# Transformer block with several attention branches, cross-attention and routed experts

A Trainium2 kernel in Tile, and a series of changes to it. Each change is traced through the code, then its result is given.

Weights stream from DRAM into the six-slot tag `w`; `split` makes a rounded F32R high part on ScalarE and a remainder on VectorE, and `slab` sums three products per chunk into two `acc` banks. Between these matmuls `pump.step()` advances Python generators, which write the attention heads, the row statistics and each slab's finish into the same instruction stream. `pump.banks` counts the four `att` PSUM banks, and `pump.width` limits how many queued generators are interleaved. Tile derives the semaphores from tile accesses, and a tile's slot returns once all accesses to that tile are done. After the attention stages come the router, 32 experts taken in pairs with 64 slots each, a fallback under `tc.If(full > SL)`, and a final normalisation.

## The inputs

The reference program's inputs, by name, type and shape:

~~~text
x: float32 [1, 256, 2048]
mem: float32 [1, 256, 2048]
positions: int32 [1, 256]
g_mix: float32 [1, 2048]
w_in: float32 [1, 2048, 9752]
cmp_pe_k: float32 [1, 32, 128]
cmp_w1_k: float32 [1, 4096, 128]
cmp_w2_k: float32 [1, 128, 128]
cmp_pe_v: float32 [1, 32, 128]
cmp_w1_v: float32 [1, 4096, 128]
cmp_w2_v: float32 [1, 128, 128]
w_br_nsa: float32 [1, 1024, 2048]
w_br_sb: float32 [1, 1024, 2048]
w_o: float32 [1, 2048, 2048]
g_cross: float32 [1, 2048]
g_mem: float32 [1, 2048]
w_cq: float32 [1, 2048, 512]
w_ck: float32 [1, 2048, 512]
w_cv: float32 [1, 2048, 512]
w_co: float32 [1, 512, 2048]
g_moe: float32 [1, 2048]
w_rg: float32 [1, 2048, 4]
b_rg: float32 [1, 4]
w_re: float32 [1, 2048, 32]
b_re: float32 [1, 32]
w_eg: float32 [1, 4, 8, 2048, 512]
w_eu: float32 [1, 4, 8, 2048, 512]
w_ed: float32 [1, 4, 8, 512, 2048]
g_final: float32 [2048]
~~~

## The kernel

This version passes the check below. Parts that the changes do not touch are left out, as marked.

~~~python
import math
from collections import deque
from contextlib import ExitStack
import numpy as np
import concourse.bass as bass
import concourse.tile as tile
from concourse import mybir
from concourse._compat import with_exitstack
F32 = mybir.dt.float32
F32R = mybir.dt.float32r
BF = mybir.dt.bfloat16
I32 = mybir.dt.int32
AF = mybir.ActivationFunctionType
OP = mybir.AluOpType
AX = mybir.AxisListType
P = 128
D = 2048
T = 256
NEG = -1e30
EPS = 1e-6
SCALE = 128.0 ** -0.5
NE = 32
SL = 64
TWO_PI_PARTS = 6
MANUAL = False
def _pi_parts():
    r, parts = 2.0 * math.pi, []
    for _ in range(TWO_PI_PARTS - 1):
        e = math.floor(math.log2(r)) - 5
        c = math.floor(r / 2.0 ** e) * 2.0 ** e
        parts.append(c)
        r -= c
    parts.append(r)
    return parts
_CST = {}
def _constants():
    p = np.arange(P)[:, None]
    c = np.arange(P)[None, :]
    parts = [
        ("ident", (p == c).astype(np.float32)),
        ("causal", np.where(c > p, NEG, 0.0)),
        ("strict", np.where(p >= c, NEG, 0.0)),
# ... lines 43 to 48 left out
    for i in range(2):
        t = p + i * P
        parts.append((f"cmpb{i}", np.where((blk < 15) & (16 * blk + 31 <= t), 0.0, NEG)))
    parts.append(("vis", np.concatenate([(p >= 31).astype(np.float32), np.ones((P, 1))], 1)))
    parts.append(("iota", np.broadcast_to(np.concatenate([np.arange(SL), np.arange(SL)]), (P, 2 * SL))))
    inv = np.float32(500000.0) ** (-np.arange(16, dtype=np.float32) * np.float32(2.0 / 32))
    parts.append(("inv", np.broadcast_to(inv, (P, 16))))
    s = np.zeros((P, 32))
    s[np.arange(P), np.arange(P) % 32] = 1.0
    parts.append(("fold", s))
    parts.append(("desc", np.broadcast_to(64.0 - np.arange(8), (P, 8))))
    off = 0
    for n, a in parts:
# ... lines 62 to 64 left out
_CST_ARRAY = _constants()
class Pump:
    def __init__(self, banks):
        self.queue, self.active, self.done = deque(), [], set()
        self.banks, self.width = banks, 2
    def add(self, gen, name=None):
        self.queue.append((gen, name))
    def now(self, gen, name=None):
        self.active.insert(0, (gen, name, True))
    def step(self):
        while self.queue and sum(not x[2] for x in self.active) < self.width:
            self.active.append((*self.queue.popleft(), False))
        for it in list(self.active):
            try:
                next(it[0])
            except StopIteration:
                self.active.remove(it)
                self.done.add(it[1])
    def until(self, *names):
        for _ in range(4000):
            if all(n in self.done for n in names):
                return
            self.step()
        raise RuntimeError(f"never done: {names}")
    def wait(self, *names):
        while not all(n in self.done for n in names):
            yield
    def take(self, n=1):
        while self.banks < n:
            yield
        self.banks -= n
    def give(self, n=1):
        self.banks += n
@with_exitstack
def tile_block(ctx: ExitStack, tc: tile.TileContext, A, out, stop=None, dbg=None):
    nc = tc.nc
    mm = nc.tensor.matmul
    V, S = nc.vector, nc.scalar
    manual = ctx.enter_context(ExitStack())
    if MANUAL:
        manual.enter_context(tc.manual_schedule())
    cst = ctx.enter_context(tc.tile_pool(name="cst", bufs=1))
    big = ctx.enter_context(tc.tile_pool(name="big", bufs=22))
    wpool = ctx.enter_context(tc.tile_pool(name="wpool", bufs=6))
    ps = ctx.enter_context(tc.tile_pool(name="ps", bufs=4, space=bass.MemoryType.PSUM))
    sm = ctx.enter_context(tc.tile_pool(name="sm", bufs=4))
    rt = ctx.enter_context(tc.tile_pool(name="rt", bufs=1))
    att_stack, whl_stack = ExitStack(), ExitStack()
    att = att_stack.enter_context(tc.tile_pool(name="att", bufs=2))
    whl = whl_stack.enter_context(tc.tile_pool(name="whl", bufs=2, side="right"))
    pump = Pump(4)
    def a4(shape, dt, name):
        return big.tile(shape, dt, name=name, tag="a4")
    def wload(ap, pool=None):
        t = (pool or wpool).tile(list(ap.shape), F32, name="w", tag="w")
        nc.sync.dma_start(t, ap)
        return t
    def tap(name, ap):
        if dbg is not None and "d_" + name in dbg:
            nc.sync.dma_start(dbg["d_" + name], ap)
    def psum(tag, name="pt"):
        return ps.tile([P, 512], F32, name=name, tag=tag)
    def tok(i):
        return slice(i * P, (i + 1) * P)
    def split(hi, lo, src, scale=None):
        if scale is None:
            S.copy(hi, src)
            V.tensor_tensor(lo, src, hi.bitcast(F32), op=OP.subtract)
        else:
            S.activation(hi, src, AF.Copy, scale=scale)
            V.scalar_tensor_tensor(lo, src, scale, hi.bitcast(F32), op0=OP.mult, op1=OP.subtract)
    gains = cst.tile([P, 4, 16], F32, name="gains")
    ct = cst.tile([P, _CST_ARRAY.shape[1]], F32, name="ct")
    pos_i = cst.tile([P, 2], I32, name="pos_i")
    gw = att.tile([P, 16, 24], F32, name="gw", tag="sba")
    peT = cst.tile([P, 2, 32], F32, name="peT")
    w2 = cst.tile([P, 2, P], F32, name="w2")
    wr = cst.tile([P, 16, 36], F32, name="wr")
    br = cst.tile([P, 36], F32, name="br")
    def load_small():
        nc.sync.dma_start(ct, A["cst"])
        nc.sync.dma_start(pos_i, A["pos"])
        nc.sync.dma_start(peT, A["peT"])
        nc.sync.dma_start(w2, A["w2"])
        nc.sync.dma_start(gw, A["w_g"])
        nc.sync.dma_start(wr, A["w_r"])
        nc.sync.dma_start(br, A["b_r"].to_broadcast([P, 36]))
    def C(n):
        o, w = _CST[n]
        return ct[:, o:o + w]
    ident = C("ident")
    every = range(4)
    order = [A["w_in"][s, q] for s in (0, 1, 4, 2, 3, 5, 6, 7, 8, 9, 10, 11, 12, 13, 14) for q in every]
    order += [A["w_bra"][s, q] for s in every for q in range(2)]
    for s in every:
        order += [A["w_in"][15 + s, q] for q in every] + [A["w_brb"][s, q] for q in range(2)]
    order += [A["w_o"][s, q] for s in every for q in every]
    for n in ("w_cq", "w_ck", "w_cv"):
        order += [A[n][q] for q in every]
    order += [A["w_co"][s] for s in every]
    st = {"used": 0, "split": 0}
    halves, raw = {}, {}
    def split_next():
        n = st["split"]
        if n >= 2 * len(order):
            return
        st["split"] += 1
        c, hh = divmod(n, 2)
        if c not in raw:
            raw[c] = wload(order[c])
        wh = whl.tile([P, 2, 512], F32R, name="wh")
        wl = whl.tile([P, 2, 512], F32R, name="wl")
        split(wh, wl, raw[c][:, 2 * hh:2 * hh + 2])
        halves[n] = (wh, wl)
    def next_half():
        n = st["used"]
        st["used"] += 1
        while st["split"] <= n + 1 and st["split"] < 2 * len(order):
            split_next()
        return halves.pop(n)
    count = [0]
    def slab(nq, L, finish, name, pre=None, steps=1):
        if count[0] >= 2:
            pump.until(f"slab{count[0] - 2}")
        acc = [psum("acc", "acc") for _ in range(2)]
        for q in range(nq):
            if pre:
                pre(q)
            for hh in range(2):
                wh, wl = next_half()
                hi, lo = L[q]
                for jj in range(2):
                    j = 2 * hh + jj
                    first, last = q + j == 0, 4 * q + j == 4 * nq - 1
                    for i in range(2):
                        mm(acc[i], hi[:, j, tok(i)], wh[:, jj], start=first, stop=False)
                        mm(acc[i], hi[:, j, tok(i)], wl[:, jj], start=False, stop=False)
                        mm(acc[i], lo[:, j, tok(i)], wh[:, jj], start=False, stop=last)
                    for _ in range(steps):
                        pump.step()
        me = f"slab{count[0]}"
        count[0] += 1
        def run():
            yield from finish(acc)
            pump.done.add(me)
        pump.now(run(), name)
    def rstd_of(ss, name, keep):
        v = sm.tile([P, 2], F32, name="rv")
        V.tensor_scalar(v, ss, 1.0 / D, EPS, op0=OP.mult, op1=OP.add)
        r = keep.tile([P, 2], F32, name=name)
        S.activation(r, v, AF.Ln)
        S.activation(r, r, AF.Exp, scale=-0.5)
        t = sm.tile([P, 2], F32, name="rt")
        V.tensor_tensor(t, r, r, op=OP.mult)
        V.tensor_tensor(t, t, v, op=OP.mult)
        V.tensor_scalar(t, t, -0.5, 1.5, op0=OP.mult, op1=OP.add)
        V.tensor_tensor(r, r, t, op=OP.mult)
        return r
    def row_stats(tiles, name, res, key):
        ss = sm.tile([P, 2, 2], F32, name="ss")
        for h in range(2):
            tiles.append(wload(A[key][h]))
            yield
            for i in range(2):
                junk = att.tile([P, 1024], BF, name="junk", bufs=1)
                S.activation(junk, tiles[h][:, i], AF.Square, accum_out=ss[:, i, h:h + 1])
                yield
        s2 = sm.tile([P, 2], F32, name="s2")
        V.tensor_reduce(out=s2, in_=ss, axis=AX.X, op=OP.add)
        yield
        res[name] = rstd_of(s2, name, cst)
    R = {}
    identb = cst.tile([P, P], BF, name="identb")
    causb = cst.tile([P, P], BF, name="causb")
    strb = cst.tile([P, P], BF, name="strb")
    cmpb = cst.tile([P, 2, 16], BF, name="cmpb")
    cosx = cst.tile([P, 2, 32], F32, name="cosx")
    sinx = cst.tile([P, 2, 32], F32, name="sinx")
    def tables():
        V.tensor_copy(identb, ident)
        V.tensor_copy(causb, C("causal"))
        V.tensor_copy(strb, C("strict"))
        for i in range(2):
            V.tensor_copy(cmpb[:, i], C(f"cmpb{i}"))
        yield
        pos_f = sm.tile([P, 2], F32, name="pos_f")
        V.tensor_copy(pos_f, pos_i)
        ang = sm.tile([P, 2, 16], F32, name="ang")
        for i in range(2):
            V.tensor_scalar(ang[:, i], C("inv"), pos_f[:, i:i + 1], None, op0=OP.mult)
        yield
        nrot = sm.tile([P, 2, 16], F32, name="nrot")
        V.tensor_scalar(nrot, ang, 1.0 / (2.0 * math.pi), None, op0=OP.mult)
        V.tensor_scalar(nrot, nrot, 12582912.0, 12582912.0, op0=OP.add, op1=OP.subtract)
        for c in _pi_parts():
            V.scalar_tensor_tensor(ang, nrot, -float(c), ang, op0=OP.mult, op1=OP.add)
            yield
        V.tensor_scalar(ang, ang, 3.1415925, -3.1415925, op0=OP.min, op1=OP.max)
        S.activation(sinx[:, :, 16:32], ang, AF.Sin)
        V.tensor_scalar(sinx[:, :, 0:16], sinx[:, :, 16:32], -1.0, None, op0=OP.mult)
        S.activation(ang, ang, AF.Abs)
        V.tensor_scalar(ang, ang, -1.0, math.pi / 2, op0=OP.mult, op1=OP.add)
        S.activation(cosx[:, :, 0:16], ang, AF.Sin)
        V.tensor_copy(cosx[:, :, 16:32], cosx[:, :, 0:16])
    def scales():
        yield from row_stats(R["x_rows"], "rx", R, "x_nat")
        R["rxs"] = cst.tile([P, 2], F32, name="rxs")
        V.tensor_scalar(R["rxs"], R["rx"], SCALE, None, op0=OP.mult)
        R["nrx"] = cst.tile([P, 2], F32, name="nrx")
        V.tensor_scalar(R["nrx"], R["rx"], -1.0, None, op0=OP.mult)
    def natural(acc, scale, n=512):
        nat = att.tile([P, 512], F32, name="nat")
        S.activation(nat[:, :n], acc, AF.Copy, scale=scale)
        return nat
    def rope(nat, i, nh):
        x = nat[:, :nh * P].rearrange("p (h d) -> p h d", h=nh)
        t1 = att.tile([P, 4, 32], F32, name="rope1")
        t2 = att.tile([P, 4, 32], F32, name="rope2")
        cb = cosx[:, i, None, :].to_broadcast([P, nh, 32])
        V.tensor_tensor(t1[:, :nh], x[:, :, 0:32], cb, op=OP.mult)
        for a, b in ((0, 16), (16, 0)):
            sb = sinx[:, i, None, a:a + 16].to_broadcast([P, nh, 16])
            V.tensor_tensor(t2[:, :nh, a:a + 16], x[:, :, b:b + 16], sb, op=OP.mult)
        V.tensor_tensor(x[:, :, 0:32], t1[:, :nh], t2[:, :nh], op=OP.add)
    def to_T(nat, n, dst, i):
        yield from pump.take()
        tp = psum("att", "tp")
        for x in range(n):
            nc.tensor.transpose(tp[:, tok(x)], nat[:, tok(x)], ident)
        yield
        V.tensor_copy(dst[:, :, tok(i)], tp[:, :n * P].rearrange("p (h t) -> p h t", h=n))
        pump.give()
    kvcT = a4([P, 4, T], F32, "kvcT")
    def fin_kvc(acc):
        yield from pump.wait("scales", "tables")
        for i in range(2):
            nat = natural(acc[i], R["rx"][:, i:i + 1])
            yield
            rope(nat, i, 2)
            yield
            yield from to_T(nat, 4, kvcT, i)
    kcT = cst.tile([P, 2, 16], F32, name="kcT")
    vc = cst.tile([16, 2, P], F32, name="vc")
    def compress():
        hid = []
        for b in range(2):
            xb = a4([P, 32, 32], F32, "xb")
            nc.gpsimd.memset(xb, 0.0)
            yield from pump.wait("kvc")
            for kv in range(2):
                src = kvcT[:, 2 * b + kv].rearrange("p (c l) -> p l c", l=16)
                for a in range(2):
                    V.tensor_tensor(xb[:, 16 * a:16 * a + 16, kv * 16:kv * 16 + 15], src[:, :, a:a + 15],
                                    peT[:, b, 16 * a:16 * a + 16, None].to_broadcast([P, 16, 15]), op=OP.add)
                yield
            yield from pump.take()
            hp = psum("att", "hp")
            for h in range(2):
                w = att.tile([P, 16, P], F32, name="PT1", tag="PT1", bufs=1)
                nc.sync.dma_start(w, A["w1"][b, h])
                for ll in range(16):
                    l = 16 * h + ll
                    j = l % 4
                    mm(hp[32 * j:32 * j + 32, :P], xb[:, l], w[:, ll], start=l < 4, stop=l >= 28)
                yield
            hs = att.tile([P, P], F32, name="hs")
            V.tensor_copy(hs, hp[:, :P])
            yield
            ht = hp[:, P:]
            mm(ht[:, :32], hs, C("fold"), start=True, stop=True)
            yield
            e = sm.tile([P, 32], F32, name="he")
            S.activation(e, ht[:, :32], AF.Exp, scale=-1.0)
            V.tensor_scalar(e, e, 1.0, None, op0=OP.add)
            V.reciprocal(e, e)
            hd = sm.tile([P, 32], F32, name="hd")
            V.tensor_tensor(hd, ht[:, :32], e, op=OP.mult)
            pump.give()
            hid.append(hd)
            yield
        yield from pump.take()
        kp = psum("att", "kp")
        mm(kp[:, :32], w2[:, 0], hid[0], start=True, stop=True)
        V.tensor_copy(kcT.rearrange("p a b -> p (a b)"), kp[:, :32])
        for kv in range(2):
            mm(kp[:16, 128 + kv * P:128 + (kv + 1) * P], hid[1][:, kv * 16:kv * 16 + 16], w2[:, 1], start=True, stop=True)
        V.tensor_copy(vc.rearrange("p a b -> p (a b)"), kp[:16, 128:128 + 2 * P])
        pump.give()
    kswT = a4([P, 4, T], F32, "kswT")
    vsw = a4([P, 2, 512], F32, "vsw")
    def fin_kv(c):
        def fin(acc):
            yield from pump.wait("scales", "tables")
            for i in range(2):
                nat = natural(acc[i][:, :256], R["rx"][:, i:i + 1], 256)
                S.activation(vsw[:, i, c * 256:c * 256 + 256], acc[i][:, 256:], AF.Copy, scale=R["rx"][:, i:i + 1])
                yield
                rope(nat, i, 2)
                yield
                yield from to_T(nat, 2, kswT[:, 2 * c:2 * c + 2], i)
        return fin
    def fin_T(dst, scale, roped):
        def fin(acc):
            for i in range(2):
                nat = natural(acc[i], R[scale][:, i:i + 1])
                yield
                if roped:
                    rope(nat, i, 4)
                    yield
                yield from to_T(nat, 4, dst, i)
        return fin
    def fin_nat(dst, scale):
        def fin(acc):
            for i in range(2):
                S.activation(dst[:, i], acc[i], AF.Copy, scale=R[scale][:, i:i + 1])
                yield
        return fin
    gn = cst.tile([P, 2, 24], F32, name="gn")
    def head_gates():
        gs = a4([P, 16, 64], F32R, "gs")
        nc.gpsimd.memset(gs.bitcast(F32), 0.0)
        split(gs[:, :, 0:24], gs[:, :, 32:56], gw)
        yield
# ... lines 388 to 393 left out
        gc = att.tile([64, T], F32, name="gc", bufs=1)
        S.copy(gc, gp[:64, :T])
        yield
        for i in range(2):
            mm(gp[:, 256 + 32 * i:288 + 32 * i], gc[:, tok(i)], C("fold")[:64], start=True, stop=True)
        yield
        for i in range(2):
# ... lines 401 to 404 left out
    OA = [(a4([P, 4, T], F32R, "oh"), a4([P, 4, T], F32R, "ol")) for _ in range(2)]
    QN = [None, None]
    unit = {}
    def cmp_part(kv, i):
# ... lines 409 to 413 left out
        for hh in range(4):
            mm(cv[:, hh], QN[kv][:, hh, tok(i)], kcT[:, kv], start=True, stop=False)
            mm(cv[:, hh], identb, cmpb[:, i], start=False, stop=True)
        yield
        m = sm.tile([P, 4], F32, name="cm")
        V.tensor_reduce(out=m, in_=cv, axis=AX.X, op=OP.max, negate=True)
        pc = sm.tile([P, 4, 16], F32, name="pc")
        V.tensor_tensor(pc, cv, m[:, :, None].to_broadcast([P, 4, 16]), op=OP.add)
# ... lines 422 to 424 left out
        den = sm.tile([P, 4], F32, name="cden")
# ... lines 426 to 436 left out
        pcT = att.tile([16, 512], F32, name="pcT")
# ... lines 438 to 440 left out
    def sel_head(kv, i, hh):
# ... lines 442 to 444 left out
        if hh == 0:
            yield from pump.wait(("pv", kv - 1, i) if kv else "compress")
            unit[kv, i, "PT"] = att.tile([P, nb, 4, P], F32, name=f"PT{i}", tag=f"PT{i}", bufs=1)
        PT = unit[kv, i, "PT"]
        yield from pump.take()
        sp = psum("att", "sp")
        sv = sp[:, :2 * n].rearrange("p (b s) -> p b s", b=2)
        mm(sv, qT[:, hh, tok(i)], kswT[:, kv:4:2, :n], start=True, stop=False)
        mm(sv[:, :, i * P:], identb, causb[:, None, :].to_broadcast([P, 2, P]), start=False, stop=True)
        yield
        m = sm.tile([P, 2], F32, name="m")
        V.tensor_reduce(out=m, in_=sv, axis=AX.X, op=OP.max, negate=True)
        pn = att.tile([P, 2, T], F32, name="pn", bufs=3)
        den = sm.tile([P, 2], F32, name="den")
# ... lines 459 to 475 left out
    def pv_part(kv, i):
# ... lines 477 to 479 left out
        PT = unit[kv, i, "PT"]
        o = psum("att", "o")
        mm(o, vc[:, kv], unit[kv, i, "pcT"], start=True, stop=False)
        for x in range(nb):
            b, j = divmod(x, i + 1)
            mm(o, vsw[:, j, b * 256 + kv * P:b * 256 + kv * P + P], PT[:, x], start=False, stop=x == nb - 1)
        yield
        oh, ol = OA[kv]
        split(oh[:, :, tok(i)], ol[:, :, tok(i)], o.rearrange("p (h t) -> p h t", h=4))
        pump.give()
    def add_nsa(kv):
        for i in range(2):
            pump.add(cmp_part(kv, i), ("cmp", kv, i))
            for hh in range(4):
                pump.add(sel_head(kv, i, hh), (kv, i, hh))
            pump.add(pv_part(kv, i), ("pv", kv, i))
    OB = [None, None]
    KQV = [None, None]
    def sb_pair(g, pr):
# ... lines 499 to 505 left out
        Z, E, AT = [], [], []
        for x in range(2):
            hh = 2 * pr + x
            z = psum("att", "z")
            mm(z[:, 0:T], kT[:, hh, 0:P], qT[:, hh], start=True, stop=True, skip_group_check=True)
            mm(z[:, 0:P], identb, strb, start=False, stop=True, skip_group_check=True)
            mm(z[:, T:T + P], kT[:, hh, P:T], qT[:, hh, P:T], start=False, stop=True, skip_group_check=True)
            mm(z[:, T:T + P], identb, strb, start=False, stop=True, skip_group_check=True)
            Z.append(z)
        yield
        for x in range(2):
            E.append(att.tile([P, 384], F32, name="sbe"))
            S.activation(E[x], Z[x][:, :384], AF.Abs)
        yield
        for x in range(2):
            S.activation(E[x], E[x], AF.Exp, scale=-1.0)
        yield
        for x in range(2):
            S.activation(E[x], E[x], AF.Ln, bias=1.0)
        yield
        for x in range(2):
            V.scalar_tensor_tensor(E[x], Z[x][:, :384], 0.0, E[x], op0=OP.max, op1=OP.add)
        yield
        for x in range(2):
            mm(Z[x][:, :384], C("lneg"), E[x], start=False, stop=True, skip_group_check=True)
            mm(Z[x][:, P:T], C("nones"), E[x][:, T:], start=False, stop=True, skip_group_check=True)
        yield
        for x in range(2):
            AT.append(att.tile([P, 384], F32, name="sba", tag="sba"))
            S.activation(AT[x], Z[x][:, :384], AF.Exp)
        pump.give(2)
        yield
        yield from pump.take()
        o = psum("att", "o")
        ov = o.rearrange("p (h t) -> p h t", h=2)
        for x in range(2):
            hh = 2 * pr + x
            mm(ov[:, x], v[:, 0, tok(hh)], AT[x][:, :T], start=True, stop=False, skip_group_check=True)
            mm(ov[:, x, P:], v[:, 1, tok(hh)], AT[x][:, T:], start=False, stop=True, skip_group_check=True)
        yield
        oh, ol = OB[g]
        split(oh[:, 2 * pr:2 * pr + 2], ol[:, 2 * pr:2 * pr + 2], ov)
        pump.give()
    XL = []
    def xT_tile(key, q):
        t = wpool.tile([P, 4, T], F32, name="w", tag="w")
        nc.sync.dma_start(t, A[key][q])
        return t
    def xT_split(t, q, gi, L):
        L.append((a4([P, 4, T], F32R, "xhi"), a4([P, 4, T], F32R, "xlo")))
        for j in range(4):
            k = 4 * q + j
            split(L[q][0][:, j], L[q][1][:, j], t[:, j], gains[:, gi, k:k + 1])
            yield
    nc.sync.dma_start(gains, A["gains"])
    xt = [xT_tile("xT", 0)]
    raw[0] = wpool.tile([P, 4, 512], F32, name="w", tag="w")
    for hh in range(2):
        nc.sync.dma_start(raw[0][:, 2 * hh:2 * hh + 2], order[0][:, 2 * hh:2 * hh + 2])
    for q in range(1, 4):
        xt.append(xT_tile("xT", q))
        raw[q] = wload(order[q])
    w0 = [(whl.tile([P, 2, 512], F32R, name="wh"), whl.tile([P, 2, 512], F32R, name="wl")) for _ in range(2)]
    for j, _ in enumerate(xT_split(xt[0], 0, 0, XL)):
        n, jj = divmod(j, 2)
        split(w0[n][0][:, jj], w0[n][1][:, jj], raw[0][:, j])
    halves[0], halves[1] = w0
    st["split"] = 2
    def x_rest():
        for q in range(1, 4):
            yield from xT_split(xt[q], q, 0, XL)
    def pre_x(q):
        if q == 0:
            pump.now(x_rest(), "x_rest")
        if q == 1:
            load_small()
            R["x_rows"] = []
            pump.now(tables(), "tables")
        if q == 2:
            pump.now(scales(), "scales")
        while len(XL) <= q:
            pump.step()
    slab(4, XL, fin_kvc, "kvc", pre=pre_x)
    pump.add(compress(), "compress")
    slab(4, XL, fin_kv(0), "kv0")
    pump.add(head_gates(), "head_gates")
    slab(4, XL, fin_kv(1), "kv1")
    for kv in range(2):
        QN[kv] = a4([P, 4, T], F32, "qT")
        slab(4, XL, fin_T(QN[kv], "rxs", True), f"q{kv}")
        add_nsa(kv)
    for g in range(2):
        KQV[g] = (a4([P, 4, T], F32, "kT"), a4([P, 4, T], F32, "qT"), a4([P, 2, 512], F32, "v"))
        slab(4, XL, fin_T(KQV[g][0], "rx", False), f"sk{g}")
        slab(4, XL, fin_T(KQV[g][1], "rxs", False), f"sq{g}")
        slab(4, XL, fin_nat(KQV[g][2], "rx"), f"sv{g}")
        for pr in range(2):
            pump.add(sb_pair(g, pr), ("sb", g, pr))
    def fin_gate(dst):
        def fin(acc):
            for i in range(2):
                S.activation(dst[:, i], acc[i], AF.Sigmoid, scale=R["rx"][:, i:i + 1])
            yield
        return fin
    GA = []
    for s in every:
        GA.append(a4([P, 2, 512], F32, "ga"))
        slab(4, XL, fin_gate(GA[s]), f"ga{s}")
    pump.until(("pv", 0, 0), ("pv", 0, 1), ("pv", 1, 0), ("pv", 1, 1))
    def fin_ya(s):
        def fin(acc):
            for i in range(2):
                V.tensor_tensor(GA[s][:, i], GA[s][:, i], acc[i], op=OP.mult)
            yield
        return fin
# ... lines 621 to 623 left out
    ML = []
    def fin_yb(s, gb):
        def fin(acc):
            mh, ml = a4([P, 4, T], F32R, "mh"), a4([P, 4, T], F32R, "ml")
            ML.append((mh, ml))
            for i in range(2):
                V.tensor_tensor(gb[:, i], gb[:, i], acc[i], op=OP.mult)
# ... lines 631 to 646 left out
    ss1 = cst.tile([P, 2, 4], F32, name="ss1")
    def squares(xr, ss, s):
        for i in range(2):
            junk = att.tile([P, 1024], BF, name="junk", bufs=1)
            S.activation(junk[:, :512], xr[:, i], AF.Square, accum_out=ss[:, i, s:s + 1])
    def turn(xr, pr):
        tp = psum("att", "tp").rearrange("p (a t) -> p a t", a=2)
        for a in range(2):
            for i in range(2):
                nc.tensor.transpose(tp[:, a, tok(i)], xr[:, i, tok(2 * pr + a)], ident)
        return tp
    def fin_o(s, xr):
        def fin(acc):
# ... lines 660 to 663 left out
            for pr in range(2):
                yield from pump.take()
                tp = turn(xr, pr)
                yield
                for a in range(2):
                    j = 2 * pr + a
                    split(ch[:, j], cl[:, j], tp[:, a], gains[:, 1, 4 * s + j:4 * s + j + 1])
                pump.give()
            CL.append((ch, cl))
            squares(xr, ss1, s)
        return fin
    pre_o = lambda q: pump.until(f"yb{q}")
    for s in every:
        xr = a4([P, 2, 512], F32, "x1")
        nc.gpsimd.dma_start(xr, A["x_slab"][s])
        X1.append(xr)
        slab(4, ML, fin_o(s, xr), f"o{s}", pre=pre_o if s == 0 else None)
    MX, kmT, vm = [], a4([P, 4, T], F32, "kmT"), a4([P, 2, 512], F32, "vm")
    qcT = a4([P, 4, T], F32, "qcT")
    def mem_T():
        nxt = xT_tile("memT", 0)
        for q in range(4):
            cur = nxt
            if q < 3:
                nxt = xT_tile("memT", q + 1)
            yield from xT_split(cur, q, 2, MX)
            pump.done.add(f"mx{q}")
        R["m_rows"] = []
        yield from row_stats(R["m_rows"], "rm", R, "mem_nat")
    def x_scale():
        s2 = sm.tile([P, 2], F32, name="s2")
        V.tensor_reduce(out=s2, in_=ss1, axis=AX.X, op=OP.add)
        yield
        r1 = rstd_of(s2, "r1", cst)
        R["r1s"] = cst.tile([P, 2], F32, name="r1s")
        V.tensor_scalar(R["r1s"], r1, SCALE, None, op0=OP.mult)
    def fin_cq(acc):
        yield from x_scale()
        yield from fin_T(qcT, "r1s", False)(acc)
    def fin_ck(acc):
        yield from pump.wait("mem")
        yield from fin_T(kmT, "rm", False)(acc)
    pump.add(mem_T(), "mem")
    slab(4, CL, fin_cq, "cq", pre=lambda q: pump.until(f"o{q}"))
    slab(4, MX, fin_ck, "ck", pre=lambda q: pump.until(f"mx{q}"))
    OC = (a4([P, 4, T], F32R, "oh"), a4([P, 4, T], F32R, "ol"))
    def cross(hh):
        yield from pump.wait("cq", "ck")
        yield from pump.take()
        sp = psum("att", "sp").rearrange("p (i s) -> p i s", i=2)
        for i in range(2):
            mm(sp[:, i], qcT[:, hh, tok(i)], kmT[:, hh], start=True, stop=True)
        yield
        m = sm.tile([P, 2], F32, name="m")
        V.tensor_reduce(out=m, in_=sp, axis=AX.X, op=OP.max, negate=True)
        pn = att.tile([P, 2, T], F32, name="pn", bufs=3)
        den = sm.tile([P, 2], F32, name="den")
        for i in range(2):
            S.activation(pn[:, i], sp[:, i], AF.Exp, bias=m[:, i:i + 1], accum_out=den[:, i:i + 1])
        pump.give()
        yield
        V.reciprocal(den, den)
        for i in range(2):
            V.tensor_scalar(pn[:, i], pn[:, i], den[:, i:i + 1], None, op0=OP.mult)
        yield
        yield from pump.take()
        tp = psum("att", "tp").rearrange("p (j t) -> p j t", j=2)
        for j in range(2):
            for i in range(2):
                nc.tensor.transpose(tp[:, j, tok(i)], pn[:, i, tok(j)], ident)
        yield
        if hh == 0:
            unit["x"] = att.tile([P, 4, 2, T], F32, name="PT1", tag="PT1", bufs=1)
        pT = unit["x"][:, hh]
        V.tensor_copy(pT, tp)
        pump.give()
        yield from pump.wait("cv")
        yield from pump.take()
        o = psum("att", "o")
        for j in range(2):
            mm(o[:, :T], vm[:, j, tok(hh)], pT[:, j], start=j == 0, stop=j == 1)
        yield
        split(OC[0][:, hh], OC[1][:, hh], o[:, :T])
        pump.give()
    pump.width = 3
    for hh in range(4):
        pump.add(cross(hh), ("x", hh))
    slab(4, MX, fin_nat(vm, "rm"), "cv")
    pump.until(*(("x", hh) for hh in range(4)))
    ss2 = cst.tile([P, 2, 4], F32, name="ss2")
    pump.banks -= 1
    lp = psum("att", "lp")
    X2 = X1
    def fin_co(s):
        xr = X2[s]
        def fin(acc):
            for i in range(2):
                V.tensor_tensor(xr[:, i], xr[:, i], acc[i], op=OP.add)
            yield
            nt = a4([P, 4, T], F32, "nt")
            for pr in range(2):
                yield from pump.take()
# ... lines 766 to 772 left out
            for j in range(4):
                k = 4 * s + j
                for i in range(2):
                    mm(lp[:, i * 36:i * 36 + 36], nt[:, j, tok(i)], wr[:, k], start=k + i == 0, stop=k == 15,
                       skip_group_check=True)
        return fin
    for s in every:
        slab(1, [OC], fin_co(s), f"co{s}")
    pump.until(*(f"co{s}" for s in every))
    s2 = sm.tile([P, 2], F32, name="s2")
    V.tensor_reduce(out=s2, in_=ss2, axis=AX.X, op=OP.add)
    r2 = rstd_of(s2, "r2", cst)
    def r_(shape, name):
        return rt.tile(shape, F32, name=name)
    def bc(ap, axis, shape):
        return ap.unsqueeze(axis).to_broadcast(shape)
# ... lines 789 to 791 left out
    def first_max(src, n, name):
        m = r_([P, 2], name + "m")
        V.tensor_reduce(out=m, in_=src, axis=AX.X, op=OP.max)
        q = r_([P, 2, n], name + "q")
        V.tensor_tensor(q, src, bc(m, 2, [P, 2, n]), op=OP.is_equal)
        dsc = bc(C("desc")[:, :n], 1, [P, 2, n])
        V.tensor_tensor(q, q, dsc, op=OP.mult)
        f = r_([P, 2], name + "f")
        V.tensor_reduce(out=f, in_=q, axis=AX.X, op=OP.max)
        V.tensor_tensor(q, dsc, bc(f, 2, [P, 2, n]), op=OP.is_equal)
        return m, q
# ... lines 803 to 836 left out
    rk = psum("acc", "rk")
    mm(rk[:, 0:32], C("before"), sel[:, 0], start=True, stop=True)
    mm(rk[:, 32:64], C("ones"), sel[:, 0], start=True, stop=False)
    mm(rk[:, 32:64], C("before"), sel[:, 1], start=False, stop=True)
    for i in range(2):
        mm(rk[:, 64:96], C("ones"), sel[:, i], start=i == 0, stop=i == 1)
    most = r_([P, 1], "most")
    V.tensor_reduce(out=most, in_=rk[:, 64:96], axis=AX.X, op=OP.max)
    most_i = rt.tile([P, 1], I32, name="most_i")
# ... lines 846 to 849 left out
    if stop == "front":
        for s in every:
            nc.sync.dma_start(dbg["x2"][:, :, s], X2[s])
        nc.sync.dma_start(dbg["lg"], lg)
        nc.sync.dma_start(dbg["comb"], comb)
        nc.sync.dma_start(dbg["slot"], slot)
        att_stack.close()
        whl_stack.close()
# ... lines 858 to 860 left out
    mo = ctx.enter_context(tc.tile_pool(name="mo", bufs=2))
    wleft = ctx.enter_context(tc.tile_pool(name="wleft", bufs=3))
    wright = ctx.enter_context(tc.tile_pool(name="wright", bufs=2, side="right"))
    YS = [a4([P, 2, 512], F32, "y") for _ in every]
    slots = [wpool] * 6 + [wleft] * 3 + [wright] * 2
    loaded = [0]
    def wnext(ap):
        p = slots[loaded[0] % len(slots)]
        loaded[0] += 1
        return wload(ap, p)
    XT = {}
    def gather_unit(g, u):
# ... lines 873 to 881 left out
        if pr == 0:
            L.append(a4([P, 4, T], F32, "xt"))
        gp = psum("att", "gx").rearrange("p (a t) -> p a t", a=2)
        for a in range(2):
# ... lines 886 to 890 left out
    def scatter(first, pT, ds, s):
        for i in range(2):
            yp = psum("att", "yp")
            mm(yp, pT[:, i], ds, start=True, stop=True)
            V.tensor_tensor(YS[s][:, i], (X2 if first else YS)[s][:, i], yp, op=OP.add)
    for u in range(8):
        gather_unit(0, u)
    bg, pend = deque(), deque()
    for p in range(NE // 2):
# ... lines 900 to 902 left out
        pcm = mo.tile([P, 2, 2, SL], F32, name="pcm")
# ... lines 904 to 908 left out
        H = []
        pT = mo.tile([P, 2, P], F32, name="pT")
        for x in range(2):
            e = 2 * p + x
            es = slice((e % 4) * SL, (e % 4) * SL + SL)
            L = XT[g][0]
# ... lines 915 to 941 left out
            h = mo.tile([P, 4, SL], F32, name="h", bufs=3)
            S.activation(h, tp[:, :, :SL], AF.Silu)
            V.tensor_tensor(h, h, tp[:, :, SL:], op=OP.mult)
            H.append(h)
        for s in every:
            wd = [wnext(A["w_ed"][2 * p + x, s]) for x in range(2)]
# ... lines 948 to 954 left out
            S.copy(ds, dd)
            pend.append((p == 0, pT, ds, s))
            if s:
                scatter(*pend.popleft())
# ... lines 959 to 961 left out
    with tc.If(full > SL):
        over = mo.tile([P, 2, 32], F32, name="over")
        V.tensor_scalar(over, slot, float(SL), None, op0=OP.is_ge)
        V.tensor_tensor(over, over, comb, op=OP.mult)
        dg = mo.tile([P, 2, P], F32, name="pT")
        for i in range(2):
            V.tensor_scalar(dg[:, i], ident, r2[:, i:i + 1], None, op0=OP.mult)
        XA = []
        for q in range(4):
            xt = a4([P, 4, T], F32, "xt")
            for j in range(4):
                gp = psum("att", "gx")
                for i in range(2):
                    mm(gp[:, tok(i)], X2[q][:, i, tok(j)], dg[:, i], start=True, stop=True)
                S.activation(xt[:, j], gp[:, :T], AF.Copy, scale=gains[:, 3, 4 * q + j:4 * q + j + 1])
            XA.append(xt)
        with tc.For_i(0, NE, 1) as e:
            co = mo.tile([P, 2], F32, name="co")
# ... lines 980 to 982 left out
            for q in range(4):
                for b, key in enumerate(("w_eg", "w_eu")):
                    w = wpool.tile([P, 4, 512], F32, name="w", tag="w")
                    nc.sync.dma_start(w, A[key][bass.ds(e, 1), q].rearrange("o p j c -> (o p) j c"))
                    for j in range(4):
                        for i in range(2):
                            mm(gu[2 * b + i], XA[q][:, j, tok(i)], w[:, j], start=q + j == 0, stop=q + j == 6)
            HT = []
            for i in range(2):
# ... lines 992 to 998 left out
                V.tensor_copy(h, tp)
                HT.append(h)
            for s in every:
                w = wpool.tile([P, 4, 512], F32, name="w", tag="w")
                nc.sync.dma_start(w, A["w_ed"][bass.ds(e, 1), s].rearrange("o p f c -> (o p) f c"))
                for i in range(2):
                    yp = psum("att", "yp")
# ... lines 1006 to 1009 left out
    for h in range(2):
        nc.gpsimd.dma_start(gf[h].rearrange("p a b -> p (a b)"), A["g_final"][:, h * 1024:(h + 1) * 1024].to_broadcast([P, 1024]))
    ss3 = rt.tile([P, 2, 4], F32, name="ss3")
    for s in range(4):
# ... lines 1014 to 1016 left out
    s2 = sm.tile([P, 2], F32, name="s2")
    V.tensor_reduce(out=s2, in_=ss3, axis=AX.X, op=OP.add)
    r3 = rstd_of(s2, "r3", rt)
    for s in range(4):
        for i in range(2):
            V.scalar_tensor_tensor(YS[s][:, i], YS[s][:, i], r3[:, i:i + 1], gf[s // 2][:, s % 2], op0=OP.mult, op1=OP.mult)
        nc.sync.dma_start(out[:, :, s * 512:(s + 1) * 512].rearrange("i p c -> p i c"), YS[s])
_IN_ORDER = [1024, 1536, 0, 512, 2048, 3608, 2584, 4632, 4120, 3096, 5144] + [5656 + 512 * s for s in range(8)]
def layout(inputs):
    f = {k: np.asarray(v) for k, v in inputs.items()}
    cc = np.ascontiguousarray
    def slabs(w, cols):
        k = w.shape[0] // 512
        return np.stack([cc(w[:, c:c + 512].reshape(k, 4, P, 512).transpose(0, 2, 1, 3)) for c in cols])
    def halves(x):
        return cc(x.reshape(2, P, 2, 1024).transpose(2, 1, 0, 3))
    def tr(x):
        return cc(x.T.reshape(4, 4, P, T).transpose(0, 2, 1, 3))
    x, mem, w_in = f["x"][0], f["mem"][0], f["w_in"][0]
    every = range(0, D, 512)
    A = {
        "xT": tr(x), "memT": tr(mem), "x_nat": halves(x), "mem_nat": halves(mem),
        "x_slab": cc(x.reshape(2, P, 4, 512).transpose(2, 1, 0, 3)),
        "pos": cc(f["positions"].reshape(2, P).T.astype(np.int32)),
# ... lines 1041 to 1043 left out
        "peT": cc(np.stack([f["cmp_pe_k"][0].T, f["cmp_pe_v"][0].T], 1)),
        "w1": cc(np.stack([f[n][0].reshape(2, 16, P, P).transpose(0, 2, 1, 3)
                           for n in ("cmp_w1_k", "cmp_w1_v")])),
        "w2": cc(np.stack([f["cmp_w2_k"][0], f["cmp_w2_v"][0]], 1)),
# ... lines 1048 to 1060 left out
def kernel(**inputs):
    import concourse.bacc as _bacc
    from concourse.bass_utils import run_bass_kernel_spmd as _run
    arrays = layout(inputs)
    nc = _bacc.Bacc("TRN2", target_bir_lowering=False, num_devices=1)
    A = {n: nc.dram_tensor("in_" + n, a.shape, mybir.dt.from_np(a.dtype), kind="ExternalInput").ap()
         for n, a in arrays.items()}
    out = nc.dram_tensor("out", (2, P, D), F32, kind="ExternalOutput").ap()
    with tile.TileContext(nc) as tc:
        tile_block(tc, A, out)
    r = _run(nc, [{"in_" + n: a for n, a in arrays.items()}], core_ids=[0])
    return r.results[0]["out"].reshape(1, T, D)
~~~

## The check

Each version is built for the chip and then run in the instruction-level simulator with its race detector on. The run must end, and the outputs must be finite and agree with the reference within bounds. A version can fail by a data race (a PSUM bank conflict among them), a semaphore race, a deadlock, NaN or inf, wrong values, a read of memory that it has not written, or a refusal by the build. The simulator fills memory that was never written with NaN and refuses most reads of bytes that still belong to an earlier tile. Tile gives a tile its slot at its first write; tiles of one tag take their slots in the order in which the code first writes them, while other ready work may be reordered; a deadlock over slots is found when the kernel is built.

## Change 1, to the kernel above

~~~diff
--- before.py
+++ after.py
@@ -22,7 +22,7 @@
 NE = 32
 SL = 64
 TWO_PI_PARTS = 6
-MANUAL = False
+MANUAL = True
 def _pi_parts():
     r, parts = 2.0 * math.pi, []
     for _ in range(TWO_PI_PARTS - 1):
@@ -220,11 +220,11 @@
         V.tensor_scalar(t, t, -0.5, 1.5, op0=OP.mult, op1=OP.add)
         V.tensor_tensor(r, r, t, op=OP.mult)
         return r
-    def row_stats(tiles, name, res, key):
+    def rows(key):
+        return [wload(A[key][h]) for h in range(2)]
+    def row_stats(tiles, name, res):
         ss = sm.tile([P, 2, 2], F32, name="ss")
         for h in range(2):
-            tiles.append(wload(A[key][h]))
-            yield
             for i in range(2):
                 junk = att.tile([P, 1024], BF, name="junk", bufs=1)
                 S.activation(junk, tiles[h][:, i], AF.Square, accum_out=ss[:, i, h:h + 1])
@@ -267,7 +267,7 @@
         S.activation(cosx[:, :, 0:16], ang, AF.Sin)
         V.tensor_copy(cosx[:, :, 16:32], cosx[:, :, 0:16])
     def scales():
-        yield from row_stats(R["x_rows"], "rx", R, "x_nat")
+        yield from row_stats(R["x_rows"], "rx", R)
         R["rxs"] = cst.tile([P, 2], F32, name="rxs")
         V.tensor_scalar(R["rxs"], R["rx"], SCALE, None, op0=OP.mult)
         R["nrx"] = cst.tile([P, 2], F32, name="nrx")
@@ -579,7 +579,7 @@
             pump.now(x_rest(), "x_rest")
         if q == 1:
             load_small()
-            R["x_rows"] = []
+            R["x_rows"] = rows("x_nat")
             pump.now(tables(), "tables")
         if q == 2:
             pump.now(scales(), "scales")
@@ -681,15 +681,14 @@
     MX, kmT, vm = [], a4([P, 4, T], F32, "kmT"), a4([P, 2, 512], F32, "vm")
     qcT = a4([P, 4, T], F32, "qcT")
     def mem_T():
-        nxt = xT_tile("memT", 0)
+        mt = []
         for q in range(4):
-            cur = nxt
-            if q < 3:
-                nxt = xT_tile("memT", q + 1)
-            yield from xT_split(cur, q, 2, MX)
+            mt.append(xT_tile("memT", q))
+        R["m_rows"] = rows("mem_nat")
+        for q in range(4):
+            yield from xT_split(mt[q], q, 2, MX)
             pump.done.add(f"mx{q}")
-        R["m_rows"] = []
-        yield from row_stats(R["m_rows"], "rm", R, "mem_nat")
+        yield from row_stats(R["m_rows"], "rm", R)
     def x_scale():
         s2 = sm.tile([P, 2], F32, name="s2")
         V.tensor_reduce(out=s2, in_=ss1, axis=AX.X, op=OP.add)
@@ -745,7 +744,7 @@
         yield
         split(OC[0][:, hh], OC[1][:, hh], o[:, :T])
         pump.give()
-    pump.width = 3
+    pump.width = 4
     for hh in range(4):
         pump.add(cross(hh), ("x", hh))
     slab(4, MX, fin_nat(vm, "rm"), "cv")
~~~

The change turns on `MANUAL`, issues the row loads through a new `rows` ahead of `row_stats`, issues all six `mem_T` loads before its first split, and raises `pump.width` to 4. Two things are to be checked: whether those loads can take the six `w` slots without waiting on work queued behind them, and whether four `cross` heads can share three `pn` buffers in written order.

At `pre_x(1)` the second `x_nat` load is the seventh unread `w` tile, but `raw[1]`'s second half is split next from data already loaded, so a slot returns. `mem_T` first runs in slab `cq`'s first half. That one `next` writes four `memT` loads, two `mem_nat` loads and one split of `mt[0]`; the half's other `pump.step()` writes a second split. At half 1, `split_next` calls `raw[c] = wload(order[c])`, a seventh tile for six slots. Splits `j` = 2 and 3 of `mt[0]`, and every reader of the other five, are unwritten.

Under `manual_schedule` each engine keeps written order. The load needs one of these six released, and `mt[0]` has the earliest remaining readers. On ScalarE, `mt[0]`'s split `j` = 2 stands behind `S.copy(hi, src)` of the new chunk. That copy needs the load, so the circle is closed.

At width 4, all four heads write `pn` before any transpose reads one, with `bufs=3`: a second fault. The heads wait for `"ck"`, a slab written after `cq`, so the `w` circle is met first.

Verdict: it deadlocks.

Result: the version deadlocked.

~~~text
DeadlockException: Deadlock detected!
Tile w_5143 (needed by I-5144, InstDMACopy from kernel.py::120) is waiting for a slot of tag 'w' (without tag= or offset=, a tile's tag is its name) of pool 'wpool' (bufs=6); all of that tag's slots are held by w_5112, w_5114, w_5116, w_5118, w_5120, w_5122.
If the tiles on a line above must be live at the same time, raise bufs= for their tag or give some of them another tag.
  line 1068, in kernel: with tile.TileContext(nc) as tc:
~~~

## Change 2, to the kernel above

~~~diff
--- before.py
+++ after.py
@@ -321,7 +321,7 @@
             hp = psum("att", "hp")
             for h in range(2):
                 w = att.tile([P, 16, P], F32, name="PT1", tag="PT1", bufs=1)
-                nc.sync.dma_start(w, A["w1"][b, h])
+                nc.gpsimd.dma_start(w, A["w1"][b, h])
                 for ll in range(16):
                     l = 16 * h + ll
                     j = l % 4
~~~

The change issues the two `w1` loads per branch in `compress` from the `gpsimd` queue instead of the `sync` queue. Two things are to be checked: whether each load into the single `PT1` buffer still waits for the matmuls reading its previous contents, and whether the `gpsimd` memsets of `xb` and `gs` and these loads can all proceed without a circular wait.

Two branches with two halves each make four loads into the one `PT1` slot. A tile's accessors are its load and the 16 matmuls reading `w[:, ll]`, and the slot passes on only after all of them. Tile places these waits on whichever engine issues the load, and each matmul waits for that load's completion, so no half is overwritten while it is read. The transfer is a plain copy; the Trainium skill's page "DMA: Bandwidth & Descriptors" bars only the plain transpose from GpSimd.

In `compress`, `gpsimd` gets a memset of `xb`, two loads, another memset and two loads; the memset of `gs` comes from `head_gates`. The memsets need only `a4` slots: eight `xhi`/`xlo`, `kvcT`, two `xb`, `kswT`, `vsw` and `gs` make 14 of 22. A branch's second load waits for matmuls on `xb`, which come from the earlier memset and from VectorE adds of `kvcT` and `peT`. `peT` arrives on `sync`, and `kvcT` comes from VectorE. No link needs a later `gpsimd` instruction, so the waits form a chain with an end.

Verdict: it passes the check.

Result: the version passed the check.

## Change 3, to the kernel above

~~~diff
--- before.py
+++ after.py
@@ -170,7 +170,7 @@
             return
         st["split"] += 1
         c, hh = divmod(n, 2)
-        if c not in raw:
+        if hh == 0:
             raw[c] = wload(order[c])
         wh = whl.tile([P, 2, 512], F32R, name="wh")
         wl = whl.tile([P, 2, 512], F32R, name="wl")
~~~

The change makes `split_next` load `raw[c]` whenever `hh == 0`, instead of only when `c` is absent from `raw`. Two things are to be checked: whether the preloaded `raw[1]` to `raw[3]` tiles, replaced before any split reads them, give back their `w` slots, and whether the repeated loads can take slots among `xt` and `x_rows` without a deadlock.

`st["split"] = 2` keeps chunk 0 out of `split_next`, and from chunk 4 on the key is absent at `hh == 0` in any case. Only `raw[1]`, `raw[2]` and `raw[3]` are loaded twice, from the same `order[c]`; at `hh == 1` the second tile is reused, so both halves are split from the same bytes as before. Each first tile has a single accessor, its DMA. A tile's release depends on its accessors alone, so that slot returns when the load has landed.

The eight opening tiles share six slots. `xt[3]` and `raw[3]` follow into slots freed by `raw[1]`, which has no reader, and by tiles such as `xt[0]` and `raw[0]`, whose splits are written there. The reload of `raw[1]` comes at half 1 of `kvc`, with only `xt[1]`, `xt[2]` and `xt[3]` awaiting reads. At half 3 they are `xt[2]` and `xt[3]`; at half 5, `xt[3]` and the first `x_rows` tile. The `xt` splits need only `xt`, `gains` and eight of 22 `a4` slots, never a reload, so every load finds a slot.

Verdict: it passes the check.

Result: the version passed the check.

## Change 4, to the kernel above

~~~diff
--- before.py
+++ after.py
@@ -22,7 +22,7 @@
 NE = 32
 SL = 64
 TWO_PI_PARTS = 6
-MANUAL = False
+MANUAL = True
 def _pi_parts():
     r, parts = 2.0 * math.pi, []
     for _ in range(TWO_PI_PARTS - 1):
@@ -745,7 +745,7 @@
         yield
         split(OC[0][:, hh], OC[1][:, hh], o[:, :T])
         pump.give()
-    pump.width = 3
+    pump.width = 4
     for hh in range(4):
         pump.add(cross(hh), ("x", hh))
     slab(4, MX, fin_nat(vm, "rm"), "cv")
~~~

The change sets `MANUAL` to true, so `tile_block` enters `tc.manual_schedule()`, and raises `pump.width` from 3 to 4 before the `cross` heads are added. Two things are to be checked: whether every `w` load in `row_stats` and `mem_T` can get its slot without waiting on work queued behind it, and whether four `cross` heads can share three `pn` buffers in written order.

`scales` writes its first load at step 9 of `kvc`, where only `xt[3]` and `raw[3]` still lack readers, and that tile's squares precede the second load. `mem_T` holds `cur` and `nxt` beside one `raw` chunk. Three unread tiles in six slots leave these loads nothing to await behind them.

By slab `cv` `mem_T` has ended, so width 4 admits all four heads. `fin_ck` ends at step 5, and there each head takes one of the four banks. At step 6, the end of half 2, all four write their Exp; the fourth `pn` needs a slot held by heads 0 to 2. Half 3's `split` is written next, and only step 7 writes head 0's `V.reciprocal(den, den)` and scaling of `pn`.

In manual order the fourth Exp blocks ScalarE, with `S.copy(hi, src)` behind it. VectorE stops at the subtract that reads `hi`. Head 0's scaling stands behind that, its transposes need the scaling, and its `pn` is never released. On `sync`, six further loads fill `w` with their copies stuck, so the seventh waits too.

Verdict: it deadlocks.

Result: the version deadlocked.

~~~text
DeadlockException: Deadlock detected!
Tile w_6167 (needed by I-6168, InstDMACopy from kernel.py::120) is waiting for a slot of tag 'w' (without tag= or offset=, a tile's tag is its name) of pool 'wpool' (bufs=6); all of that tag's slots are held by w_5609, w_5680, w_5714, w_5774, w_5818, w_5887.
Tile pn_5605 (needed by I-5607, InstActivation from kernel.py::722) is waiting for a slot of tag 'pn' (without tag= or offset=, a tile's tag is its name) of pool 'att' (bufs=3); all of that tag's slots are held by pn_5587, pn_5593, pn_5599.
If the tiles on a line above must be live at the same time, raise bufs= for their tag or give some of them another tag.
  line 1069, in kernel: with tile.TileContext(nc) as tc:
~~~
